# A change to a kernel

A Trainium2 kernel in Tile. Each change is traced through the code before it is run; then its result is given, and at the end why.

## The inputs

From the reference program:

~~~python
D_MODEL = 1024
BATCH = 1
SEQ = 512
DEPTH = 1
SB_HEADS = 16
SB_HEAD_DIM = 64
SB_WIDTH = SB_HEADS * SB_HEAD_DIM
RET_HEADS = 4
RET_QK_DIM = 256
RET_V_DIM = 2 * RET_QK_DIM
RET_QK_WIDTH = RET_HEADS * RET_QK_DIM
RET_V_WIDTH = RET_HEADS * RET_V_DIM
N_BRANCH = 2
BLOCK = 128
D_FF = -(-8 * D_MODEL // (3 * 256)) * 256
ROPE_BASE = 10000.0
EPS = 1e-6
N_MOD = 6
IN_SPLITS = (SB_WIDTH, 2 * SB_WIDTH, 3 * SB_WIDTH,
             3 * SB_WIDTH + RET_QK_WIDTH,
             3 * SB_WIDTH + 2 * RET_QK_WIDTH,
             3 * SB_WIDTH + 2 * RET_QK_WIDTH + RET_V_WIDTH,
             3 * SB_WIDTH + 2 * RET_QK_WIDTH + 2 * RET_V_WIDTH)
IN_WIDTH = 3 * SB_WIDTH + 2 * RET_QK_WIDTH + 2 * RET_V_WIDTH + N_BRANCH * D_MODEL
MEM_LEN = 256
MIX_WIDTH = D_MODEL
GDN_HEADS = 4
GDN_HEAD_DIM = 128
GDN_WIDTH = GDN_HEADS * GDN_HEAD_DIM
CFM_WIDTH = MIX_WIDTH - GDN_WIDTH
GDN_SHORT_CONV = 4
CHUNK = 64
CFM_KERNEL = 31
XATTN_HEADS = 4
D_FF_2 = 2816
FFN_CONV = 3
def setup_inputs(seed=0):
    out = dict(first_inputs(seed))
    for name, value in second_inputs(seed + 1).items():
        if name != "x":
            out[name + "_2"] = value
    return out
def setup_inputs(seed=0):
    import zlib
    import numpy as np
    out = dict(_drawn_inputs(seed))
    spreads = {}
    factors = {'g_norm1': 3.233,
     'b_branch': 8.0,
     'g_norm2': 3.221,
     'cfm_ln_b_2': 4.643,
     'ffn_conv_b_2': 3.966,
     'cfm_dw_b_2': 2.728}
    for name, (base, spread) in spreads.items():
        noise = np.random.default_rng([zlib.crc32(name.encode()), seed]).standard_normal(out[name].shape)
        drawn = base * np.exp(spread * noise) if base else spread * noise
        out[name] = jnp.asarray(drawn.astype(out[name].dtype))
    for name, factor in factors.items():
        out[name] = (out[name] * factor).astype(out[name].dtype)
    return out
~~~

## The kernel

This version passes the check below. Parts that the changes do not touch are left out, as marked.

~~~python
from contextlib import ExitStack, nullcontext
import numpy as np
import concourse.bass as bass
import concourse.tile as tile
from concourse import mybir
F32 = mybir.dt.float32
F32R = mybir.dt.float32r
AF = mybir.ActivationFunctionType
ALU = mybir.AluOpType
PSUM = bass.MemoryType.PSUM
T = 512
D = 1024
# ... lines 13 to 18 left out
PAIR = 'abce'
MTAG='W'
# ... lines 21 to 41 left out
class Stop(Exception):
    pass
def build(tc, I, out, stop=None, dbg=None):
    with ExitStack() as ctx:
        try:
            _build(ctx, tc, I, out, stop, dbg)
        except Stop:
            pass
def _build(ctx, tc, I, out, stop, dbg):
    nc = tc.nc
    V, A, G, PE, SY = nc.vector, nc.scalar, nc.gpsimd, nc.tensor, nc.sync
    class Phase:
        def __init__(self, name, bufs):
            self.cm = tc.tile_pool(name=name, bufs=bufs, reuse_waits="tile")
            self.pool, self.open = self.cm.__enter__(), True
            ctx.callback(self.close)
        def close(self):
            if self.open:
                self.open = False
                self.cm.__exit__(None, None, None)
    def dump(name, parts):
        if dbg is not None:
            dbg(name, parts)
    def stage(name):
        if stop == name:
            raise Stop()
    if True:
        con = ctx.enter_context(tc.tile_pool(name="con", bufs=1))
        wp = ctx.enter_context(tc.tile_pool(name="wp", bufs=3))
# ... lines 71 to 74 left out
        pacc = ctx.enter_context(tc.tile_pool(name="pacc", bufs=4, space=PSUM))
        pw = ctx.enter_context(tc.tile_pool(name="pw", bufs=4, space=PSUM))
        def acc():
            return pacc.tile([128, 512], F32, tag="acc", name="acc")
# ... lines 79 to 93 left out
        def atile(j, lo):
            n = f"a{'l' if lo else 'h'}{j}"
            return ap_.tile([128, 512], F32R, tag=n, name=n)
        def xtile(j):
            return xp.tile([128, 512], F32, tag=f"x{j}", name=f"x{j}")
        def split(hi, lo, src, scale=None):
            if scale is None:
                A.activation(hi, src, AF.Copy)
                V.tensor_tensor(lo, src, f32(hi), ALU.subtract)
            else:
                if isinstance(scale, float):
                    A.activation(hi, src, AF.Copy, scale=scale)
                else:
                    A.activation(hi, src, AF.Identity, scale=scale)
                V.scalar_tensor_tensor(lo, src, scale, f32(hi), ALU.mult, ALU.subtract)
# ... lines 109 to 112 left out
        def piece(W, c, k0, nk, parts=None):
            raw = wp.tile([128, 1024], F32, tag="raw", name="raw")
            n = nk * 256
            SY.dma_start(raw[:, :n], W[c, :, k0 * 256:k0 * 256 + n])
            if parts:
                got = [], []
                for i in range(0, nk, 2):
                    hi, lo = parts.pop(0)(), parts.pop(0)()
# ... lines 121 to 126 left out
            hi = wp.tile([128, 1024], F32R, tag="whi", name="whi")
            lo = wp.tile([128, 1024], F32R, tag="wlo", name="wlo")
# ... lines 129 to 133 left out
        def dense(*a, **kw):
            for _ in dense_steps(*a, **kw):
                pass
        def dense_steps(W, c, acts, evac, k_base=0, tail=False, head=False):
            kt = len(acts)
            n = acts[0][0].shape[-1]
            full, half = slice(0, n), [slice(0, n // 2), slice(n // 2, n)]
            bank = {}
            for sl in (half if tail else [full]):
                for j in range(2):
                    bank[j, sl.start] = acc()
            got = {}
            def mms(k0, nk, sl):
                hi, lo = got[k0]
                for j in range(2):
                    o = bank[j, sl.start if tail else 0][:, sl]
                    for k in range(nk):
                        ah, al = acts[k0 + k]
                        wh, wl = (t[k][:, j * 128:j * 128 + 128] for t in (hi, lo))
                        first, last = k0 + k == 0, k0 + k == kt - 1
                        PE.matmul(o, wh, ah[:, sl], start=first, stop=False)
                        PE.matmul(o, wh, al[:, sl], start=False, stop=False)
                        PE.matmul(o, wl, ah[:, sl], start=False, stop=last)
            pcs = kpieces(kt)
            held = pcs[-2:] if tail or head else []
            for k0, nk in pcs:
                with ahead():
                    got[k0] = piece(W, c, k_base + k0, nk)
                if (k0, nk) not in held:
                    for sl in (half if tail else [full]):
                        mms(k0, nk, sl)
                    yield
            for sl in half if held else []:
                for k0, nk in held:
                    mms(k0, nk, sl)
                if tail:
                    for j in range(2):
                        evac(j, bank[j, sl.start][:, sl], sl)
                yield
            if not tail:
                with ahead():
                    for j in range(2):
                        evac(j, bank[j, 0][:, full], full)
        def dense_pair(W, cs, acts, evacs, parts, tail=False):
            kt = len(acts)
            bank = {(g, j): acc() for g in range(2) for j in range(2)}
            got = [[(k0, *piece(W, c, k0, nk, parts if g else None)) for k0, nk in kpieces(kt)]
                   for g, c in enumerate(cs)]
            for sl in HALVES:
                for g in range(2):
                    for k0, hi, lo in got[g]:
                        for j in range(2):
                            o = bank[g, j][:, sl]
                            for k in range(len(hi)):
                                wh, wl = (t[k][:, j * 128:j * 128 + 128] for t in (hi, lo))
                                ah, al = (a[:, sl] for a in acts[k0 + k])
                                first, last = k0 + k == 0, k0 + k == kt - 1
                                PE.matmul(o, wh, ah, start=first, stop=False)
                                PE.matmul(o, wh, al, start=False, stop=False)
                                PE.matmul(o, wl, ah, start=False, stop=last)
                    if tail:
                        with tc.high_priority(offset=NPRI):
                            for j in range(2):
                                evacs[g](j, bank[g, j][:, sl], sl)
                    elif sl.start:
                        for j in range(2):
                            evacs[g](j, bank[g, j], FULL)
        def dense_tok(W, c, acts, evac):
            kt = len(acts)
            nb = acts[0][0].shape[-1] // 256
            ps = [acc() for _ in range(nb)]
            for k0, nk in kpieces(kt):
                with ahead():
                    hi, lo = piece(W, c, k0, nk)
                for tb in range(2 * nb):
                    o = ps[tb // 2][:, (tb % 2) * 256:(tb % 2) * 256 + 256]
                    for k in range(nk):
                        ah, al = acts[k0 + k]
                        ah, al = ah[:, tb * 128:tb * 128 + 128], al[:, tb * 128:tb * 128 + 128]
                        wh, wl = hi[k], lo[k]
                        first = k0 + k == 0 and tb % 2 == 0
                        last = k0 + k == kt - 1 and tb % 2 == 1
                        PE.matmul(o, ah, wh, start=first, stop=False)
                        PE.matmul(o, ah, wl, start=False, stop=False)
                        PE.matmul(o, al, wh, start=False, stop=last)
# ... lines 219 to 221 left out
        def together(*gens):
            gens = list(gens)
            while gens:
                for g in list(gens):
                    if next(g, 1):
# ... lines 227 to 232 left out
        def tok_sums(sq, sl=FULL):
            ps = ws()
            for b in range((sl.stop - sl.start) // 128):
                o = sl.start + b * 128
                PE.matmul(ps[:, b:b + 1], sq[:, o:o + 128], ones[:, 0:1], start=True, stop=True)
# ... lines 238 to 250 left out
        class SumSq:
            def __init__(self, pool, tag, n=512):
                self.pool, self.tag, self.n, self.acc, self.seen = pool, tag, n, None, set()
            def add(self, src, sl=None, scale=1.0):
                sl = sl or slice(0, self.n)
                if self.acc is None:
                    self.acc = self.pool.tile([128, self.n], F32, tag=self.tag + "a", name=self.tag + "a", bufs=1)
                if not self.seen or (len(self.seen) == 1 and self.seen != {0, 1} and sl.start // 256 not in self.seen
                                     and sl.stop - sl.start < self.n):
                    A.activation(self.acc[:, sl], src, AF.Square, scale=scale)
                else:
                    s = self.pool.tile([128, self.n], F32, tag=self.tag, name=self.tag)
                    A.activation(s[:, sl], src, AF.Square, scale=scale)
                    V.tensor_tensor(self.acc[:, sl], self.acc[:, sl], s[:, sl], ALU.add)
                self.seen |= {0, 1} if sl.stop - sl.start == self.n else {sl.start // 256}
            def inv(self, scale, sl=FULL, mul=None):
                n = (sl.stop - sl.start) // 128
                r = inv_sqrt(tok_sums(self.acc, sl), n, scale)
                if mul is not None:
                    V.tensor_scalar(r[:, :n], r[:, :n], mul, None, ALU.mult)
                return r
            def row(self, scale, sl):
                with tc.high_priority(offset=NPRI):
                    return bcast(self.inv(scale, sl), sl)
        mod = con.tile([128, 48], F32, name="mod")
        msum = con.tile([128, 96], F32, name="msum")
        cr = Phase("cr", 1)
        crep = cr.pool.tile([128, 1024], F32, name="crep")
        def ada(b, bufs, pool=False):
# ... lines 280 to 290 left out
        sb = Phase("sb", 2)
        p = sb.pool
        xs = [xtile(j) for j in range(8)]
        for j in range(8):
            SY.dma_start(xs[j], I["xT"][j * 128:j * 128 + 128, :])
        SY.dma_start(crep, I["crep"])
        neg = p.tile([128, 128], F32, name="neg", bufs=1)
        ss = SumSq(p, "rc")
        for j in range(8):
            ss.add(xs[j])
        th = wp.tile([128, 1024], F32, tag="raw", name="raw")
# ... lines 302 to 304 left out
        A.activation(R, bcast(ss.inv(1.0 / D)), AF.Copy)
        gs = con.tile([128, 8], F32, name="gs")
        h = [(atile(j, 0), atile(j, 1)) for j in range(8)]
        def slots(i):
            return [p.tile([128, 512], F32, tag=f"o{s}{i % 8}", name="ada", bufs=1) for s in "hl"]
        def modulated():
            for j in range(8):
# ... lines 312 to 314 left out
                x = xs[j]
# ... lines 316 to 319 left out
                if j % 4 == 3:
                    yield
        SY.dma_start(neg, I["cst"][:, 128:256])
        def sb_proj(g):
# ... lines 324 to 326 left out
            def ev(dst, nm, scale):
                def f(j, ps, sl):
                    t = (t3(nm + "h"), t3(nm + "l"))
                    split(t[0], t[1], ps, scale)
                    dst.append(t)
                return f
            qk = (I["w_in"], g, h, ev(q, "q", SB_SCALE)), (I["w_in"], 4 + g, h, ev(k, "k", None))
            if g == 0:
                together(modulated(), *(dense_steps(*a) for a in qk))
            else:
                for a in qk:
                    dense(*a)
            def ev_v(j, ps, sl):
                v.append(p.tile([128, 512], F32, tag="v", name="v", bufs=3))
# ... lines 341 to 344 left out
        def sb_attn(g, q, k, v):
            for pr in range(2):
                (qh, ql), (kh, kl) = q[pr], k[pr]
                units = []
                for hh in range(2):
                    units.append([(hh, 3, 0)])
                    units.append([(hh, 2, 0), (hh, 0, 384)])
                units.append([(0, 1, 0), (1, 1, 256)])
                a_at = {}
                for u in units:
                    z = ws()
                    for hh, i, off in u:
                        r = slice(64 * hh, 64 * hh + 64)
# ... lines 358 to 368 left out
                    for hh, i, off in u:
# ... lines 370 to 372 left out
                        a_at[hh, i] = a[:, off:off + w]
# ... lines 374 to 376 left out
                for u in ([(0, 0, 0)], [(0, 1, 0), (0, 3, 384)], [(1, 0, 0)], [(1, 1, 0), (1, 3, 384)],
                          [(0, 2, 0), (1, 2, 256)]):
                    ps = ws()
                    for hh, j, off in u:
                        for i in range(j, 4):
                            PE.transpose(ps[:, off + (i - j) * 128:off + (i - j) * 128 + 128],
                                         a_at[hh, i][:, j * 128:j * 128 + 128], idn)
                    t = p.tile([128, 512], F32, tag="at", name="at", bufs=5)
                    A.activation(t, ps, AF.Copy)
                    for hh, j, off in u:
                        at[hh, j] = t[:, off:off + 512 - 128 * j]
                ps = ws()
                for j in range(4):
                    for hh in range(2):
                        c = (j % 2) * 256 + pr * 128 + 64 * hh
                        PE.matmul(ps[64 * hh:64 * hh + 64, j * 128:512], v[j // 2][:, c:c + 64], at[hh, j],
                                  start=j == 0, stop=j == 3)
                split(*osb[2 * g + pr], ps)
        lo_eng[0] = G
        nxt = sb_proj(0)
        osb = [tuple(p.tile([128, 512], F32R, tag=f"o{s}{j}", name=f"o{s}{j}", bufs=1) for s in "hl")
# ... lines 398 to 404 left out
        dump("osb", [f32(t[0]) for t in osb])
        stage("sb")
        mg = [xtile(j) for j in range(8)]
        for c in range(4):
            def ev_g(j, ps, sl):
                A.activation(mg[2 * c + j], ps, AF.Identity, bias=par("bbr", 2 * c + j))
            dense(I["w_in"], 36 + c, h, ev_g)
        lo_eng[0] = V
        boost[0] = 0
        with tc.issue_after(last_exp[0].ins):
            for m in mg:
                A.activation(m, m, AF.Sigmoid)
        for c in range(4):
            def ev_m(j, ps, sl):
                m = mg[2 * c + j]
                V.tensor_tensor(m, ps, m, ALU.mult)
            dense(I["w_proj_sb"], c, osb, ev_m)
        sb.close()
        dump("msb", mg)
        stage("msb")
        rt = Phase("rt", 2)
        p = rt.pool
        cs = p.tile([128, 512], F32, name="cs", bufs=1)
        SY.dma_start(cs, I["rot"][0])
# ... lines 429 to 431 left out
        def rot_evac(dst, nm):
            got = {}
            def f(j, ps, sl):
# ... lines 435 to 437 left out
                for s in range(2):
                    t1 = p.tile([128, 512], F32, tag="t1", name="t1")
                    t2 = p.tile([128, 512], F32, tag="t2", name="t2")
                    V.tensor_tensor(t1, got[0], sn if s else cs, ALU.mult)
                    V.tensor_tensor(t2, got[1], cs if s else sn, ALU.mult)
                    V.tensor_tensor(t1, t1, t2, ALU.add if s else ALU.subtract)
                    t = (p.tile([128, 512], F32R, tag=f"{nm}h{s}", name=f"{nm}h{s}", bufs=1),
                         p.tile([128, 512], F32R, tag=f"{nm}l{s}", name=f"{nm}l{s}", bufs=1))
                    split(t[0], t[1], t1)
                    dst.append(t)
            return f
        def ret_qk(hd):
            q, k = [], []
            dense(I["w_in"], 12 + hd, h, rot_evac(q, "q"))
            dense(I["w_in"], 16 + hd, h, rot_evac(k, "k"))
            return q, k
        qk = ret_qk(0)
        for hd in range(4):
# ... lines 456 to 459 left out
            for c in range(2):
                def ev_v(b, ps, sl):
                    t = (p.tile([128, 512], F32R, tag=f"vh{c}{b}", name=f"vh{c}{b}", bufs=1),
                         p.tile([128, 512], F32R, tag=f"vl{c}{b}", name=f"vl{c}{b}", bufs=1))
                    split(t[0], t[1], ps)
# ... lines 465 to 467 left out
            for j in range(4):
# ... lines 469 to 473 left out
                s = p.tile([128, 512], F32, tag="t1", name="t1")
# ... lines 475 to 477 left out
                split(t[0], t[1], s[:, :n])
                st.append(t)
            ss = SumSq(p, "t2")
            o = []
            for e in range(4):
# ... lines 483 to 489 left out
                ss.add(t)
                o.append(t)
            R = bcast(ss.inv(1.0 / 512))
# ... lines 493 to 495 left out
            def ev_gate(j, ps, sl):
                e = len(og)
                sg = p.tile([128, 512], F32, tag="t1", name="t1")
# ... lines 499 to 502 left out
                split(t[0], t[1], sg)
                og.append(t)
            for c in range(2):
                dense(I["w_in"], 28 + 2 * hd + c, h, ev_gate)
            if hd < 3:
                qk = ret_qk(hd + 1)
            if hd == 0:
                dump("og0", [f32(t[0]) for t in og])
            for c in range(4):
# ... lines 512 to 517 left out
                dense(I["w_proj_ret"], c, og, ev_r, k_base=4 * hd)
            for b in range(8):
                w = wp.tile([128, 1024], F32, tag="raw", name="raw")
                ada(16 + 8 * hd + b, (w[:, :512], w[:, 512:]))
        dump("ar", ar)
        stage("ret")
        for c in range(4):
            def ev_b(j, ps, sl):
                m = mg[2 * c + j]
                t = p.tile([128, 512], F32, tag="t1", name="t1")
                A.activation(t, ps, AF.Sigmoid, bias=par("bbr", 8 + 2 * c + j))
                V.tensor_tensor(t, t, ar[2 * c + j], ALU.mult)
                V.tensor_tensor(m, m, t, ALU.add)
            dense(I["w_in"], 40 + c, h, ev_b)
        dump("mg", mg)
        ms = [(atile(j, 0), atile(j, 1)) for j in range(8)]
        for j in range(8):
            split(ms[j][0], ms[j][1], mg[j])
        rt.close()
        cr.close()
        ff = Phase("ff", 2)
        p = ff.pool
        def mem_tiles():
            mt = []
            for i in range(2):
                m = wp.tile([128, 1024], F32, tag="raw", name="raw")
                SY.dma_start(m, I["memT"][:, i * 1024:i * 1024 + 1024])
                mt += [m[:, j * 256:j * 256 + 256] for j in range(4)]
            return mt
        xs = [xtile(j) for j in range(8)]
        for j in range(8):
            SY.dma_start(xs[j], I["xT"][j * 128:j * 128 + 128, :])
        ss = SumSq(p, "sq")
        def hid_parts(i):
            return [lambda n=f"h{s}{i + j}": p.tile([128, 512], F32R, tag=n, name=n, bufs=1)
                    for j in range(4) for s in "hl"]
        ev2 = []
        for c in range(4):
            def ev_x(j, ps, sl, c=c):
                x = xs[2 * c + j][:, sl]
                V.scalar_tensor_tensor(x, ps, mod[:, 16 + 2 * c + j:17 + 2 * c + j], x, ALU.mult, ALU.add)
                ss.add(x, sl)
            if 'a' in PAIR and c >= 2:
                ev2.append(ev_x)
                if c == 3:
                    dense_pair(I["w_out"], (2, 3), ms, ev2, hid_parts(10), tail=True)
            else:
                dense(I["w_out"], c, ms, ev_x, tail=c == 3)
        dump("x2", xs)
        stage("x2")
        gs2 = con.tile([128, 8], F32, name="gs2")
        V.scalar_tensor_tensor(gs2, mod[:, 32:40], 1.0, par("g2", 0, 8), ALU.add, ALU.mult)
        h = [(atile(j, 0), atile(j, 1)) for j in range(8)]
        for sl in HALVES:
            R = ss.row(1.0 / D, sl)
            for j in range(8):
                t = p.tile([128, 256], F32, tag="tn", name="tn", bufs=5)
                V.tensor_tensor(t, xs[j][:, sl], R, ALU.mult)
                A.activation(t, t, AF.Identity, scale=gs2[:, j:j + 1], bias=mod[:, 24 + j:25 + j])
                A.activation(h[j][0][:, sl], t, AF.Copy)
                (G if j % 2 else V).tensor_tensor(h[j][1][:, sl], t, f32(h[j][0][:, sl]), ALU.subtract)
        hid = []
        rmem = con.tile([128, 2], F32, name="rmem")
        def mem_norm():
            ss = SumSq(p, "sq", 256)
            for m in mem_tiles():
                ss.add(m)
            V.tensor_copy(rmem, ss.inv(1.0 / D, HALVES[0])[:, 0:2])
        for c in range(11):
            sgs = []
            if c == 6:
                mem_norm()
            def ev_a(j, ps, sl):
                sg = p.tile([128, 512], F32, tag="t1", name="t1")
                A.activation(sg, ps, AF.Silu)
                sgs.append(sg)
            def ev_u(j, ps, sl):
                sg = sgs[j]
                V.tensor_tensor(sg, sg, ps, ALU.mult)
                i = 2 * c + j
                t = (p.tile([128, 512], F32R, tag=f"hh{i}", name=f"hh{i}", bufs=1),
                     p.tile([128, 512], F32R, tag=f"hl{i}", name=f"hl{i}", bufs=1))
                split(t[0], t[1], sg)
                hid.append(t)
            if 'b' in PAIR and c == 0:
                dense_pair(I["w_ffn_in"], (0, 11), h, (ev_a, ev_u), hid_parts(14))
                continue
            dense(I["w_ffn_in"], c, h, ev_a, head=c == 0)
            dense(I["w_ffn_in"], 11 + c, h, ev_u)
        ss = SumSq(p, "sq")
        s2 = SumSq(p, "sr")
        gg = con.tile([128, 8], F32, name="gg")
        V.tensor_tensor(gg, par("gf", 0, 8), par("ng", 0, 8), ALU.mult)
        h = [(atile(j, 0), atile(j, 1)) for j in range(8)]
        for c in range(4):
            def ev_x(j, ps, sl):
                i = 2 * c + j
                x = xs[i][:, sl]
                V.scalar_tensor_tensor(x, ps, mod[:, 40 + i:41 + i], x, ALU.mult, ALU.add)
                split(h[i][0][:, sl], h[i][1][:, sl], x, gg[:, i:i + 1])
                ss.add(x, sl)
                s2.add(x, sl, scale=par("gf", i))
            dense(I["w_ffn_out"], c, hid, ev_x, tail=c == 3)
        dump("x3", xs)
        p1, p2 = tok_sums(ss.acc), tok_sums(s2.acc)
# ... lines 623 to 633 left out
        q0 = dense_steps(I["w_in_2"], 0, h, lambda *a: q0_evac[0](*a), head=True)
        for _ in range(2):
            next(q0)
# ... lines 637 to 639 left out
        for j in range(8):
            V.scalar_tensor_tensor(xs[j], xs[j], par("gf", j), R, ALU.mult, ALU.mult)
        dump("xf", xs)
        spill = dr.tile([D, T], F32, name="spill")
        for j in range(8):
            SY.dma_start(spill[j * 128:j * 128 + 128, :], xs[j])
        ff.close()
        stage("xf")
        gd = Phase("gd", 2)
        p = gd.pool
# ... lines 650 to 662 left out
        split(w8h, w8l, w8)
# ... lines 664 to 676 left out
        av, bv, t1, t2 = s16("av"), s16("bv"), s16("t1"), s16("t2")
# ... lines 678 to 681 left out
        A.activation(t1, av, AF.Abs)
        A.activation(t1, t1, AF.Exp, scale=-1.0)
        A.activation(t1, t1, AF.Ln, bias=1.0)
        V.scalar_tensor_tensor(t1, av, 0.0, t1, ALU.max, ALU.add)
        gl_ = s16("gl_")
        V.scalar_tensor_tensor(hn(gl_), hn(t1), -1.0, ea.unsqueeze(2).to_broadcast([128, 4, 4]), ALU.mult, ALU.mult)
        beta = s16("beta")
        V.tensor_scalar(t1, bv, 0.0, None, ALU.min)
        A.activation(t1, t1, AF.Exp)
# ... lines 691 to 694 left out
        V.tensor_tensor(beta, t1, t2, ALU.mult)
# ... lines 696 to 705 left out
        def qkv_proj(grp, store):
            def ev(j, ps, sl):
# ... lines 708 to 723 left out
            if grp == 0:
                q0_evac[0] = ev
                together(q0)
            else:
                dense(I["w_in_2"], grp, h, ev)
        ogd = {}
        def gdn_head(hd, q, k, v):
# ... lines 731 to 738 left out
            for s, t in enumerate((q, k)):
                sq = tmp("Dm")
                A.activation(sq, t, AF.Square)
                for n in range(4):
                    PE.matmul(ps[:, s * 4 + n:s * 4 + n + 1], sq[:, n * 128:n * 128 + 128], ones[:, 0:1],
# ... lines 744 to 753 left out
            yield
            gcb = bcast(gc[:, cols])
            dec, ex = tmp("dec"), tmp("Dm")
            A.activation(ex, gcb, AF.Exp)
            for n in range(4):
                V.tensor_scalar(dec[:, n * 128:n * 128 + 128], gcb[:, n * 128:n * 128 + 128], col(gc, n), 0.0,
                                ALU.subtract, ALU.min)
            A.activation(dec, dec, AF.Exp)
            G.tensor_tensor(c4(dec), c4(dec), mcau.unsqueeze(1).to_broadcast([128, 4, 128]), ALU.mult)
            yield
# ... lines 764 to 768 left out
            ke, kdt, vr = tmp("ke", 4), tmp("kdt", 4), tmp("vr", 4)
            for n in range(4):
                sl = slice(n * 128, n * 128 + 128)
                A.activation(ke[:, sl], kt[:, sl], AF.Copy, scale=col(negc, n))
                A.activation(kdt[:, sl], kt[:, sl], AF.Copy, scale=kdr[:, n:n + 1])
                A.activation(vr[:, sl], vt[:, sl], AF.Copy, scale=rv[:, n:n + 1])
            yield
# ... lines 776 to 781 left out
            for n in range(4):
                sl = slice(n * 128, n * 128 + 128)
                V.scalar_tensor_tensor(U[:, sl], g1[:, sl], br2[:, n:n + 1], dec[:, sl], ALU.mult, ALU.mult)
                V.scalar_tensor_tensor(AT[:, sl], g2[:, sl], rk[:, n:n + 1], dec[:, sl], ALU.mult, ALU.mult)
            G.tensor_tensor(q, ex, q, ALU.mult)
            qe = q
            yield
# ... lines 789 to 795 left out
            yield
            if not first:
# ... lines 798 to 807 left out
                for c in range(15, 0, -1):
# ... lines 809 to 811 left out
                    pair["last"] = V.tensor_tensor(wb[:, 0:c, c:16], wb[:, 0:c, c:16], t, ALU.subtract)
# ... lines 813 to 815 left out
            yield
            W, Tt = tmp("W", 4), tmp("dec")
            wv = pair[hd // 2][:, hd % 2 * 4:hd % 2 * 4 + 4, :].unsqueeze(2).to_broadcast([128, 4, 8, 16])
            V.tensor_tensor(W.rearrange("p (n b c) -> p n b c", n=4, b=8), wv,
                            mblk.rearrange("p (b c) -> p b c", b=8).unsqueeze(1).to_broadcast([128, 4, 8, 16]), ALU.mult)
            ps = ws()
            for n in range(4):
                sl = slice(n * 128, n * 128 + 128)
                PE.transpose(ps[:, sl], W[:, sl], idn)
            A.activation(Tt, ps, AF.Copy)
            for lv in range(4, 7):
                yield
# ... lines 828 to 835 left out
                yield
                ps = ws()
                for n in range(4):
                    sl = slice(n * 128, n * 128 + 128)
                    PE.matmul(ps[:, sl], Y[:, sl], W[:, sl], start=True, stop=True)
                V.tensor_tensor(W, W, ps, ALU.subtract)
                if lv < 6:
                    ps = ws()
                    for n in range(4):
                        sl = slice(n * 128, n * 128 + 128)
                        PE.transpose(ps[:, sl], W[:, sl], idn)
                    A.activation(Tt, ps, AF.Copy)
            yield
            ps, ps2 = ws(), ws()
            for n in range(4):
                sl = slice(n * 128, n * 128 + 128)
                PE.matmul(ps[:, sl], W[:, sl], vr[:, sl], start=True, stop=True)
                PE.matmul(ps2[:, sl], ke[:, sl], W[:, sl], start=True, stop=True)
            u, tk = vr, ke
# ... lines 855 to 858 left out
            o = ke
            S = None
            for n in range(4):
# ... lines 862 to 870 left out
                if n < 3:
                    ps = ws()
                    PE.matmul(ps[:, 0:128], kdt[:, sl], vn, start=True, stop=True)
# ... lines 874 to 884 left out
                yield
            sq = tmp("Dm")
            A.activation(sq, o, AF.Square)
            ps = tok_sums(sq)
# ... lines 889 to 898 left out
        def rounds(pairs, n=99):
            with tc.high_priority(offset=GPRI):
# ... lines 901 to 903 left out
                for _ in range(n):
                    for i in pairs:
                        gens[i] = [g for g in gens[i] if not next(g, 1)]
# ... lines 907 to 909 left out
        def cfm(c):
            hold = {}
            def ev(j, ps, sl):
# ... lines 913 to 917 left out
                th = p.tile([128, 512], F32, tag="ct", name="ct")
# ... lines 919 to 924 left out
                cv.append((y, ci))
            dense(I["w_in_2"], 8 + c, h, ev)
# ... lines 927 to 932 left out
        def taps_after(c):
            with tc.issue_after(pair["last"].ins):
                taps(c)
        sg = {}
        def gates(c):
            def ev(j, ps, sl):
# ... lines 939 to 944 left out
            dense(I["w_in_2"], 6 + c, h, ev)
        mh = []
        kvd = dr.tile([8, 128, 512], F32, name="kvd")
        def memory():
# ... lines 949 to 954 left out
            for j, m in enumerate(mt):
                V.scalar_tensor_tensor(m, m, par("gmem", j), R, ALU.mult, ALU.mult)
                t = atile(j, 0)
                split(t[:, :256], t[:, 256:], m)
                mh.append((t[:, :256], t[:, 256:]))
        def keys(c):
            kvt = p.tile([128, 512], F32, tag="cy", name="kvt")
            dense(I["xa_w_kv"], c, mh, lambda j, ps, sl: A.activation(kvt[:, j * 256:j * 256 + 256], ps, AF.Copy))
# ... lines 963 to 965 left out
            dense_tok(I["xa_w_kv"], 4 + c, mh, lambda b, ps, sl: A.activation(kvt, ps, AF.Copy))
            SY.dma_start(kvd[4 + c], kvt)
        def gated(i):
            for hd in (2 * i, 2 * i + 1):
                G.tensor_tensor(sg[hd], ogd[hd], sg[hd], ALU.mult)
        steps = {"q": lambda c: qkv_proj(c, store), "h": lambda i: rounds([i]),
                 "p": lambda i: rounds([i // 10], i % 10), "x": lambda n: rounds([0, 1], n), "c": cfm, "g": gates, "f": gated,
                 "m": lambda c: memory(), "t": taps, "T": taps_after, "k": keys, "v": values}
        for st in ORDER.split():
            steps[st[0]](int(st[1:]))
        ogd = sg
        ho = [None] * 8
        def put(j, src):
            ho[j] = (atile(j, 0), atile(j, 1))
            split(ho[j][0], ho[j][1], src, 0.5)
        dump("cv", cv)
        sa = p.tile([128, 512], F32, tag="cy", name="cy")
        V.tensor_tensor(sa, cv[0], cv[1], ALU.add)
        V.tensor_tensor(sa, sa, cv[2], ALU.add)
        V.tensor_tensor(sa, sa, cv[3], ALU.add)
        mu = p.tile([128, 4], F32, name="mu", bufs=1)
        V.tensor_scalar(mu, tok_sums(sa)[:, :4], 1.0 / 512, None, ALU.mult)
        M = bcast(mu)
        ss = SumSq(p, "ct")
        for j in range(4):
            V.tensor_tensor(cv[j], cv[j], M, ALU.subtract)
            ss.add(cv[j])
        R = bcast(ss.inv(1.0 / 512))
        lgh = p.tile([128, 8], F32, name="lgh", bufs=1)
        V.tensor_scalar(lgh, par("lng", 0, 8), 0.5, None, ALU.mult)
        for j in range(4):
            V.tensor_tensor(cv[j], cv[j], R, ALU.mult)
            th = p.tile([128, 512], F32, tag="cy", name="cy")
            A.activation(th, cv[j], AF.Tanh, scale=lgh[:, j:j + 1], bias=lgh[:, 4 + j:5 + j])
            V.tensor_scalar(cv[j], cv[j], par("lng", j), par("lnb", j), ALU.mult, ALU.add)
            V.scalar_tensor_tensor(cv[j], th, 1.0, cv[j], ALU.add, ALU.mult)
        for j in range(4):
            put(j, ogd[j])
        for j in range(4):
            put(4 + j, cv[j])
        gd.close()
        km = Phase("km", 2)
        p = km.pool
        xs = [xtile(j) for j in range(8)]
        for j in range(8):
            SY.dma_start(xs[j], spill[j * 128:j * 128 + 128, :])
        ss = SumSq(p, "ct")
        ys = [None] * 8
        ev2 = []
        def held_parts(tags):
            return [lambda n=n: p.tile([128, 512], F32R, tag=n, name=n) for n in tags]
        for c in range(4):
            def ev(j, ps, sl, c=c):
                i = 2 * c + j
                if sl.start == 0:
                    ys[i] = p.tile([128, 512], F32, tag=f"ys{i}", name="ys", bufs=1)
                ss.add(ps, sl)
                A.activation(ys[i][:, sl], ps, AF.Identity, scale=par("ng", 8 + i))
            if 'c' in PAIR and c >= 2:
                ev2.append(ev)
                if c == 3:
                    dense_pair(I["w_out_2"], (2, 3), ho, ev2, held_parts([f"wp{i}" for i in range(8)]), tail=True)
            else:
                dense(I["w_out_2"], c, ho, ev, tail=c == 3)
        dump("y1", ys)
        def norm_add(ss, ys, s_next, g_next, mul=None):
            hs = [(atile(j, 0), atile(j, 1)) for j in range(8)]
            for sl in HALVES:
                R = ss.row(1.0 / D, sl)
                with tc.high_priority(offset=MPRI):
                    for j in range(8):
                        x, y = xs[j][:, sl], ys[j][:, sl]
                        V.tensor_tensor(y, y, R, ALU.mult)
                        (G if GADD[j] else V).tensor_tensor(x, x, y, ALU.add)
                        split(hs[j][0][:, sl], hs[j][1][:, sl], x, par("ng", g_next * 8 + j))
                for j in range(8):
                    s_next.add(xs[j][:, sl], sl)
            for sl in HALVES:
                A.activation(R0[:, sl], bcast(s_next.inv(1.0 / D, sl, mul), sl), AF.Copy)
            return hs
        h = norm_add(ss, ys, SumSq(p, "ct"), 2, 1.0 / 16)
        km.close()
        lo_eng[0] = V
        dump("h1", xs)
        stage("h1")
        xa = Phase("xa", 2)
        p = xa.pool
        ot = []
        q_of = [[] for _ in range(4)]
        def q_evac(hd):
            def ev(j, ps, sl):
                t = p.tile([128, 512], F32, tag="t1", name="t1")
                V.tensor_tensor(t, ps, R0, ALU.mult)
                s = (p.tile([128, 512], F32R, tag=f"qh{j}", name="qh"), p.tile([128, 512], F32R, tag=f"ql{j}", name="ql"))
                split(s[0], s[1], t)
                q_of[hd].append(s)
            return ev
        if 'd' in PAIR:
            dense_pair(I["xa_w_q"], (0, 1), h, (q_evac(0), q_evac(1)),
                       [lambda n=f"o{a}{i}": p.tile([128, 512], F32R, tag=n, name=n, bufs=1)
                        for i in range(4, 8) for a in "hl"])
        for hd in range(4):
            q = q_of[hd]
            if not q:
                dense(I["xa_w_q"], hd, h, q_evac(hd), head=hd == 0)
            khl, vhl = ([p.tile([128, 512], F32R, tag=nm + s, name=nm + s) for s in "hl"] for nm in ("xk", "xv"))
            for hl, i in ((khl, hd), (vhl, 4 + hd)):
                raw = p.tile([128, 512], F32, tag="kvr", name="kvr")
                SY.dma_start(raw, kvd[i])
                split(hl[0], hl[1], raw)
            pt = [ws(), ws()]
            pe = []
            for b in range(2):
# ... lines 1079 to 1097 left out
                pe.append(e)
            ph = []
            for m in range(2):
# ... lines 1101 to 1104 left out
                split(s[0], s[1], pt[m])
                ph.append(s)
            for d in range(2):
# ... lines 1108 to 1111 left out
                i = len(ot)
                s = tuple(p.tile([128, 512], F32R, tag=f"o{a}{i}", name=f"o{a}{i}", bufs=1) for a in "hl")
                split(s[0], s[1], ps)
                ot.append(s)
        ss = SumSq(p, "t1")
        ev2 = []
        for c in range(4):
            def ev(j, ps, sl, c=c):
                i = 2 * c + j
                if sl.start == 0:
                    ys[i] = p.tile([128, 512], F32, tag=f"ys{i}", name="ys", bufs=1)
                ss.add(ps, sl)
                A.activation(ys[i][:, sl], ps, AF.Identity, scale=par("ng", 24 + i))
            if 'e' in PAIR and c >= 2:
                ev2.append(ev)
                if c == 3:
                    dense_pair(I["xa_w_o"], (2, 3), ot, ev2,
                               held_parts([f"x{a}{b}" for a in "kv" for b in "hl"] * 2), tail=True)
            else:
                dense(I["xa_w_o"], c, ot, ev, tail=c == 3)
        dump("y2", ys)
        h = norm_add(ss, ys, SumSq(p, "t1"), 4)
        xa.close()
        dump("h2", xs)
        stage("h2")
        ff = Phase("f2", 2)
        p = ff.pool
        hid = []
        for c in range(11):
            sgs = []
            def conv(ps, i, nm):
                ci = p.tile([128, 514], F32, tag="ci", name="ci")
                G.memset(ci[:, 0:2], 0.0)
                V.tensor_tensor(ci[:, 2:514], ps, R0, ALU.mult)
                y = p.tile([128, 512], F32, tag=nm, name=nm)
                A.activation(y, ci[:, 2:514], AF.Identity, scale=par("fcw", 88 + i), bias=par("fcb", i))
                for k in range(2):
                    V.scalar_tensor_tensor(y, ci[:, k:k + 512], par("fcw", k * 44 + i), y, ALU.mult, ALU.add)
                return y
            def ev_a(j, ps, sl):
                y = conv(ps, 2 * c + j, "ya")
                A.activation(y, y, AF.Silu)
                sgs.append(y)
            def ev_u(j, ps, sl):
                i = 2 * c + j
                y = conv(ps, 22 + i, "yb")
                V.tensor_tensor(y, y, sgs[j], ALU.mult)
                t = tuple(p.tile([128, 512], F32R, tag=f"h{s}{i}", name=f"h{s}{i}", bufs=1) for s in "hl")
                split(t[0], t[1], y)
                hid.append(t)
            if 'f' in PAIR and c == 0:
                dense_pair(I["ffn_w_up"], (0, 11), h, (ev_a, ev_u),
                           [lambda n=f"h{s}{14 + j}": p.tile([128, 512], F32R, tag=n, name=n, bufs=1)
                            for j in range(4) for s in "hl"])
                continue
            dense(I["ffn_w_up"], c, h, ev_a, head=c == 0)
            dense(I["ffn_w_up"], 11 + c, h, ev_u)
        ss = SumSq(p, "ya")
        ys = [f32(atile(j, 0)) for j in range(8)]
        for c in range(4):
            def ev(j, ps, sl):
                i = 2 * c + j
                ss.add(ps, sl)
                A.activation(ys[i][:, sl], ps, AF.Identity, scale=par("ng", 40 + i))
            dense(I["ffn_w_down"], c, hid, ev, tail=c == 3)
        for sl in HALVES:
            R = ss.row(1.0 / D, sl)
            Rs = p.tile([128, 512], F32, tag="ya", name="Rs")[:, sl]
            A.activation(Rs, R, AF.Copy)
            for j in range(8):
                x, y = xs[j][:, sl], ys[j][:, sl]
                E = G if FADD[j] else V
                E.tensor_tensor(y, y, Rs if FADD[j] else R, ALU.mult)
                E.tensor_tensor(x, x, y, ALU.add)
                SY.dma_start(out[j * 128:j * 128 + 128, sl], x)
        ff.close()
def _constants():
    f = np.float32
    i = np.arange(128)
    r, c = i[:, None], i[None, :]
    cst = [np.eye(128), np.where(c < r, 0.0, -1e30), (r <= c), (r <= c)]
    for lv in range(4, 7):
        b = 1 << lv
        cst.append((r // (2 * b) == c // (2 * b)) & (r % (2 * b) < b) & (c % (2 * b) >= b))
    cst.append(r // 16 == c // 16)
# ... lines 1197 to 1209 left out
def _layout(inp):
# ... lines 1211 to 1222 left out
    for n, m in (("w_in", "w_in"), ("w_proj_sb", "w_proj_sb"), ("w_proj_ret", "w_proj_ret"), ("w_out", "w_out"),
                 ("w_ffn_in", "w_ffn_in"), ("w_ffn_out", "w_ffn_out"), ("w_out_2", "w_out_2"),
                 ("xa_w_q", "xa_w_q_2"), ("xa_w_kv", "xa_w_kv_2"), ("xa_w_o", "xa_w_o_2"),
                 ("ffn_w_up", "ffn_w_up_2"), ("ffn_w_down", "ffn_w_down_2")):
# ... lines 1227 to 1237 left out
    I = {k: nc.dram_tensor(k, v.shape, mybir.dt.from_np(v.dtype), kind="ExternalInput").ap()
         for k, v in arrays.items()}
# ... lines 1240 to 1244 left out
~~~

## The check

Each version is built for the chip and then run in the instruction-level simulator with its race detector on. The run must end, and the outputs must be finite and agree with the reference within bounds. A version can fail by a data race, a semaphore race, a deadlock, NaN or inf, wrong values, a read of memory that it has not written, or a refusal by the build. The simulator fills memory that was never written with NaN and refuses most reads of bytes that still belong to an earlier tile. Tile gives a tile its slot at its first write; tiles of one tag take their slots in the order in which the code first writes them, while other ready work may be reordered; a deadlock over slots is found when the kernel is built. The race detector takes semaphore waits and drains, with what follows from them, as order. Queue order serves between TensorE's matmuls and transposes, except in the row-tile case below; on another engine it does not order a compute instruction's write after an earlier compute instruction's read, whatever the distance. It also counts as data races, when nothing orders them, two engines on one PSUM bank and 32-partition quadrant, reads included; two matmuls from different row tiles of one tiling mode into one bank and quadrant; and two Pool instructions in which different Q7 cores both read or both write the same 16 partitions, the cores being counted from each operand's start partition. A wait on an engine's compute instruction covers its earlier compute instructions. Most reads of SBUF or PSUM bytes last written under another tensor's name are refused, padding included.

## Change 1, to the kernel above

~~~diff
--- before.py
+++ after.py
@@ -174,7 +174,10 @@
                 with ahead():
                     for j in range(2):
                         evac(j, bank[j, 0][:, full], full)
-        def dense_pair(W, cs, acts, evacs, parts, tail=False):
+        def dense_pair(*a, **kw):
+            for _ in pair_steps(*a, **kw):
+                pass
+        def pair_steps(W, cs, acts, evacs, parts, tail=False):
             kt = len(acts)
             bank = {(g, j): acc() for g in range(2) for j in range(2)}
             got = [[(k0, *piece(W, c, k0, nk, parts if g else None)) for k0, nk in kpieces(kt)]
@@ -198,6 +201,7 @@
                     elif sl.start:
                         for j in range(2):
                             evacs[g](j, bank[g, j], FULL)
+                yield
         def dense_tok(W, c, acts, evac):
             kt = len(acts)
             nb = acts[0][0].shape[-1] // 256
@@ -530,13 +534,18 @@
                 V.tensor_tensor(m, m, t, ALU.add)
             dense(I["w_in"], 40 + c, h, ev_b)
         dump("mg", mg)
-        ms = [(atile(j, 0), atile(j, 1)) for j in range(8)]
-        for j in range(8):
-            split(ms[j][0], ms[j][1], mg[j])
         rt.close()
         cr.close()
         ff = Phase("ff", 2)
         p = ff.pool
+        def hid_tile(i):
+            return tuple(p.tile([128, 512], F32R, tag=f"h{s}{i}", name=f"h{s}{i}", bufs=1) for s in "hl")
+        def hid_parts(i):
+            return [lambda n=f"h{s}{i + j}": p.tile([128, 512], F32R, tag=n, name=n, bufs=1)
+                    for j in range(4) for s in "hl"]
+        ms = [hid_tile(j) for j in range(8)]
+        for j in range(8):
+            split(ms[j][0], ms[j][1], mg[j])
         def mem_tiles():
             mt = []
             for i in range(2):
@@ -548,27 +557,21 @@
         for j in range(8):
             SY.dma_start(xs[j], I["xT"][j * 128:j * 128 + 128, :])
         ss = SumSq(p, "sq")
-        def hid_parts(i):
-            return [lambda n=f"h{s}{i + j}": p.tile([128, 512], F32R, tag=n, name=n, bufs=1)
-                    for j in range(4) for s in "hl"]
         ev2 = []
         for c in range(4):
             def ev_x(j, ps, sl, c=c):
                 x = xs[2 * c + j][:, sl]
                 V.scalar_tensor_tensor(x, ps, mod[:, 16 + 2 * c + j:17 + 2 * c + j], x, ALU.mult, ALU.add)
                 ss.add(x, sl)
-            if 'a' in PAIR and c >= 2:
-                ev2.append(ev_x)
-                if c == 3:
-                    dense_pair(I["w_out"], (2, 3), ms, ev2, hid_parts(10), tail=True)
-            else:
-                dense(I["w_out"], c, ms, ev_x, tail=c == 3)
-        dump("x2", xs)
-        stage("x2")
+            ev2.append(ev_x)
+            if c < 2:
+                dense(I["w_out"], c, ms, ev_x)
+        last = pair_steps(I["w_out"], (2, 3), ms, ev2[2:], hid_parts(10), tail=True)
         gs2 = con.tile([128, 8], F32, name="gs2")
         V.scalar_tensor_tensor(gs2, mod[:, 32:40], 1.0, par("g2", 0, 8), ALU.add, ALU.mult)
         h = [(atile(j, 0), atile(j, 1)) for j in range(8)]
         for sl in HALVES:
+            next(last)
             R = ss.row(1.0 / D, sl)
             for j in range(8):
                 t = p.tile([128, 256], F32, tag="tn", name="tn", bufs=5)
@@ -595,8 +598,7 @@
                 sg = sgs[j]
                 V.tensor_tensor(sg, sg, ps, ALU.mult)
                 i = 2 * c + j
-                t = (p.tile([128, 512], F32R, tag=f"hh{i}", name=f"hh{i}", bufs=1),
-                     p.tile([128, 512], F32R, tag=f"hl{i}", name=f"hl{i}", bufs=1))
+                t = hid_tile(i)
                 split(t[0], t[1], sg)
                 hid.append(t)
             if 'b' in PAIR and c == 0:
@@ -975,8 +977,10 @@
             steps[st[0]](int(st[1:]))
         ogd = sg
         ho = [None] * 8
+        def slot(tag, dt=F32):
+            return p.tile([128, 512], dt, tag=tag, name=tag, bufs=4)
         def put(j, src):
-            ho[j] = (atile(j, 0), atile(j, 1))
+            ho[j] = [slot(t, F32R) for t in (("sv", "vr"), ("sq", "kdt"))[j // 4]]
             split(ho[j][0], ho[j][1], src, 0.5)
         dump("cv", cv)
         sa = p.tile([128, 512], F32, tag="cy", name="cy")
@@ -1003,9 +1007,6 @@
             put(j, ogd[j])
         for j in range(4):
             put(4 + j, cv[j])
-        gd.close()
-        km = Phase("km", 2)
-        p = km.pool
         xs = [xtile(j) for j in range(8)]
         for j in range(8):
             SY.dma_start(xs[j], spill[j * 128:j * 128 + 128, :])
@@ -1018,19 +1019,17 @@
             def ev(j, ps, sl, c=c):
                 i = 2 * c + j
                 if sl.start == 0:
-                    ys[i] = p.tile([128, 512], F32, tag=f"ys{i}", name="ys", bufs=1)
+                    ys[i] = slot(("sk", "ke")[i // 4])
                 ss.add(ps, sl)
                 A.activation(ys[i][:, sl], ps, AF.Identity, scale=par("ng", 8 + i))
-            if 'c' in PAIR and c >= 2:
-                ev2.append(ev)
-                if c == 3:
-                    dense_pair(I["w_out_2"], (2, 3), ho, ev2, held_parts([f"wp{i}" for i in range(8)]), tail=True)
-            else:
-                dense(I["w_out_2"], c, ho, ev, tail=c == 3)
-        dump("y1", ys)
-        def norm_add(ss, ys, s_next, g_next, mul=None):
+            ev2.append(ev)
+            if c < 2:
+                dense(I["w_out_2"], c, ho, ev)
+        last = pair_steps(I["w_out_2"], (2, 3), ho, ev2[2:], [lambda t=t: slot(t, F32R) for t in ("W", "dec") * 4], tail=True)
+        def norm_add(last, ss, ys, s_next, g_next, mul=None):
             hs = [(atile(j, 0), atile(j, 1)) for j in range(8)]
             for sl in HALVES:
+                next(last)
                 R = ss.row(1.0 / D, sl)
                 with tc.high_priority(offset=MPRI):
                     for j in range(8):
@@ -1043,8 +1042,8 @@
             for sl in HALVES:
                 A.activation(R0[:, sl], bcast(s_next.inv(1.0 / D, sl, mul), sl), AF.Copy)
             return hs
-        h = norm_add(ss, ys, SumSq(p, "ct"), 2, 1.0 / 16)
-        km.close()
+        h = norm_add(last, ss, ys, SumSq(p, "ct"), 2, 1.0 / 16)
+        gd.close()
         lo_eng[0] = V
         dump("h1", xs)
         stage("h1")
@@ -1122,15 +1121,12 @@
                     ys[i] = p.tile([128, 512], F32, tag=f"ys{i}", name="ys", bufs=1)
                 ss.add(ps, sl)
                 A.activation(ys[i][:, sl], ps, AF.Identity, scale=par("ng", 24 + i))
-            if 'e' in PAIR and c >= 2:
-                ev2.append(ev)
-                if c == 3:
-                    dense_pair(I["xa_w_o"], (2, 3), ot, ev2,
-                               held_parts([f"x{a}{b}" for a in "kv" for b in "hl"] * 2), tail=True)
-            else:
-                dense(I["xa_w_o"], c, ot, ev, tail=c == 3)
-        dump("y2", ys)
-        h = norm_add(ss, ys, SumSq(p, "t1"), 4)
+            ev2.append(ev)
+            if c < 2:
+                dense(I["xa_w_o"], c, ot, ev)
+        last = pair_steps(I["xa_w_o"], (2, 3), ot, ev2[2:],
+                          held_parts([f"x{a}{b}" for a in "kv" for b in "hl"] * 2), tail=True)
+        h = norm_add(last, ss, ys, SumSq(p, "t1"), 4)
         xa.close()
         dump("h2", xs)
         stage("h2")
@@ -1156,13 +1152,12 @@
                 i = 2 * c + j
                 y = conv(ps, 22 + i, "yb")
                 V.tensor_tensor(y, y, sgs[j], ALU.mult)
-                t = tuple(p.tile([128, 512], F32R, tag=f"h{s}{i}", name=f"h{s}{i}", bufs=1) for s in "hl")
+                t = hid_tile(i)
                 split(t[0], t[1], y)
                 hid.append(t)
             if 'f' in PAIR and c == 0:
                 dense_pair(I["ffn_w_up"], (0, 11), h, (ev_a, ev_u),
-                           [lambda n=f"h{s}{14 + j}": p.tile([128, 512], F32R, tag=n, name=n, bufs=1)
-                            for j in range(4) for s in "hl"])
+                           hid_parts(14))
                 continue
             dense(I["ffn_w_up"], c, h, ev_a, head=c == 0)
             dense(I["ffn_w_up"], 11 + c, h, ev_u)
~~~

### Trace

1. The diff in order.
- `dense_pair` becomes a wrapper over the generator `pair_steps`, which yields after each half. It holds 4 `acc` banks.
- `ms` leaves the `atile` tags for `hh0..7`/`hl0..7` in pool `ff`. `hid_tile` and `hid_parts` are defined earlier.
- The w_out tail becomes `last`, advanced once per half inside the norm loop.
- `ho` moves to tags `sv`, `vr`, `sq`, `kdt`. `ys` moves to `sk`, `ke`. The held weights move to `W`, `dec`. Phase `km` goes and `gd` stays open.
- `norm_add` takes `last` and calls `next(last)` in each half, for w_out_2 and for xa_w_o.
- `f2` uses `hid_tile` and `hid_parts`.

2. Generator counts. The added `yield` sits in the `for sl in HALVES` body, so there are two yields. The two `next(last)` calls run the first and second half completely, evacuations included. Nothing remains after the second yield. Closes.

3. Late-bound names. Do the evacuation closures see the right objects? `ev_x` and `ev` carry `c=c`, and `ev2[2:]` holds those for c=2 and c=3. The outer `ss`, `xs` and `ys` are not rebound between the creation of `last` and its second advance. In `norm_add`, the parameters `ss` and `ys` are the same objects as the outer ones. Rebinding `h` is harmless, since `pair_steps` received `ms`, `ho` or `ot`. `hid_tile` reads `p` at call time, and `p = ff.pool` is set again for `f2`. Closes.

4. `ms` in `hh0..7`. The parts are `hid_parts(10)`, tags h10..h13, disjoint from 0..7. The next pair takes 14..17. `ev_u` for c=0 first writes `hh0` after all w_out matmuls in program order, and those do not depend on `hid`. The new `h` takes `atile` slots whose last readers are the w_in matmuls, so half 0 of `h` does not wait on half 1 of w_out. `mg` is read by the splits before `xs` takes the x tags. Closes.

5. The first norm loop with `last`. Half 0: `next(last)` adds xs[4..7][:, 0:256] to `ss.acc`, and `ss.row` reads columns 0..255. Half 1: the same for 256..511. Only one `SumSq` is live, tags `sqa` and `sq`; `mem_norm` builds another only at c == 6, after both advances. Tag `tn` has 5 slots, each released by the writes to `h`. The four `acc` banks stay with the pair, and nothing between the halves asks for `acc`. No cycle here.

6. `ho` and `ys` in `gd`. Tag counts: `ho[0..3]` put 4 tiles each in `sv` and `vr`, and `ho[4..7]` put 4 each in `sq` and `kdt`. `ys[0..3]` take 4 in `sk`, and `ys[4..7]` take 4 in `ke`. Eight held parts take 4 in `W` and 4 in `dec`. Each matches `bufs=4`. The definitions of `tmp` and `store` are left out, so a space total cannot be formed.

7. `norm_add` now interleaves two accumulators. The call is `norm_add(last, ss, ys, SumSq(p, "ct"), 2, 1.0 / 16)` with `ss = SumSq(p, "ct")`. Both therefore put `acc` in tag `cta` with `bufs=1`, and both put scratch `s` in tag `ct`. Scratch names no `bufs`, so it takes the 2 of `Phase("gd", 2)`.

8. Was sharing `cta` already a wait before the change? Old half 0 ended with `s_next.add`, whose first write needs the `cta` slot. The slot came free once `ss.row` of half 1 had read `ss.acc`. That read needed no `ct` tile, because all `ss.add` calls were finished. It was ready work and could go ahead, so the old order had a way out.

9. The new order, by hand.
- Half 0, `next(last)`: `ss.add(ps, sl)` in the evacuations for ys[4..7], half 0. `seen` is already {0, 1} from the two full-width chunks, so each add takes a `ct` scratch tile and then runs `V.tensor_tensor(self.acc...)`. These finish.
- `ss.row` half 0, then `xs` updates for j = 0..7.
- `s_next.add`, j=0: `A.activation(self.acc[:, sl], ...)`, first write of the second `cta` tile. It must wait for the release of `ss.acc`.
- `s_next.add`, j=1: `seen` is {0} and `sl.start // 256` is 0, so the else branch runs. Scratch tile one takes a `ct` slot. Its add needs `s_next.acc`, not yet written.
- j=2: scratch tile two takes the other `ct` slot. Its add waits likewise.
- j=3..7: five more `ct` tiles queue.
- Half 1, `next(last)`: `ss.add(ps, sl)` for four evacuations, each needing a `ct` tile for `A.activation(s[:, sl], ...)`, then an add into `ss.acc`.

10. Can the half 1 scratch tiles overtake? Tiles of one tag are first written in code order, so the four half 1 tiles stand behind seven of `s_next`. `tc.high_priority` around the evacuations changes priority, not that order. The two slots are released only by adds into `s_next.acc`; that tile waits for `ss.acc` to be released; `ss.acc` has the half 1 adds among its accessors; those adds need `ct` slots. The cycle is closed.

11. Does a free `ct` slot at the start break it? At most 2 slots exist, and 7 `s_next` scratch tiles must be written first, of which none can be freed before `s_next.acc` exists. Every schedule is caught. Nor can `s_next.acc` go first: it would need the single `cta` slot while `ss.acc` still has half 1 writes and the `tok_sums` read ahead.

12. The xa stage. `ss = SumSq(p, "t1")` and `SumSq(p, "t1")` share `t1a` with one slot, and `t1` has the 2 of `Phase("xa", 2)`. The same cycle is met there. The w_out stage of step 5 has no second accumulator and escapes.

13. The remaining places. In `f2`, `hid_tile(i)` and `hid_parts(14)` give the same tags as before. New operands are SBUF tiles on the same engines as before, and GpSimd still gets no PSUM operand in the printed lines.

14. Weighing. The slot cycle between `ct` and `cta` in `norm_add` is certain under any ordering and is found when the kernel is built, before any value or race can be judged. The unseen sizes in `gd` leave a smaller possibility of a space refusal. The forecast is a deadlock over slots.

Verdict before the run: it deadlocks (chance of passing: 4 in 100).

### Result

The version deadlocked.

~~~text
DeadlockException: Deadlock detected!
Tile cta_13263 (needed by I-13264, InstActivation from kernel.py::264) is waiting for a slot of tag 'cta' (without tag= or offset=, a tile's tag is its name) of pool 'gd' (bufs=1); all of that tag's slots are held by cta_12973.
Tile ct_13271 (needed by I-13272, InstActivation from kernel.py::267) is waiting for a slot of tag 'ct' (without tag= or offset=, a tile's tag is its name) of pool 'gd' (bufs=2); all of that tag's slots are held by ct_13265, ct_13268.
Tile whi_13744 (needed by I-13746, InstActivation from kernel.py::129) is waiting for a slot of tag 'whi' (without tag= or offset=, a tile's tag is its name) of pool 'wp' (bufs=3); all of that tag's slots are held by whi_13494, whi_13500, whi_13714.
Tile acc_13490 (needed by I-13504, InstMatmult from kernel.py::154) is waiting for a slot of tag 'acc' (without tag= or offset=, a tile's tag is its name) of pool 'pacc' (bufs=4); all of that tag's slots are held by acc_13069, acc_13070, acc_13071, acc_13072.
Tile raw_14056 (needed by I-14057, InstDMACopy from kernel.py::116) is waiting for a slot of tag 'raw' (without tag= or offset=, a tile's tag is its name) of pool 'wp' (bufs=3); all of that tag's slots are held by raw_13742, raw_13884, raw_13914.
If the tiles on a line above must be live at the same time, raise bufs= for their tag or give some of them another tag.
  line 1236, in kernel: with tile.TileContext(nc) as tc:
~~~

## Trying a fix

Steps 9 to 12 found it: cta_13263 is `s_next.acc`, cta_12973 is `ss.acc`, ct_13265 and ct_13268 are stranded scratch. A repair can give `s_next.acc` another slot; idle `cy` and, for xa, `kvr` serve without new space.

~~~diff
--- before.py
+++ after.py
@@ -1043,5 +1043,7 @@
                 A.activation(R0[:, sl], bcast(s_next.inv(1.0 / D, sl, mul), sl), AF.Copy)
             return hs
-        h = norm_add(last, ss, ys, SumSq(p, "ct"), 2, 1.0 / 16)
+        s2 = SumSq(p, "ct")
+        s2.acc = p.tile([128, 512], F32, tag="cy", name="cy")
+        h = norm_add(last, ss, ys, s2, 2, 1.0 / 16)
         gd.close()
         lo_eng[0] = V
@@ -1127,5 +1129,7 @@
         last = pair_steps(I["xa_w_o"], (2, 3), ot, ev2[2:],
                           held_parts([f"x{a}{b}" for a in "kv" for b in "hl"] * 2), tail=True)
-        h = norm_add(last, ss, ys, SumSq(p, "t1"), 4)
+        s2 = SumSq(p, "t1")
+        s2.acc = p.tile([128, 512], F32, tag="kvr", name="kvr")
+        h = norm_add(last, ss, ys, s2, 4)
         xa.close()
         dump("h2", xs)
~~~

With its own slot, `s_next.acc` is written in half 0, so the scratch adds of `s_next` run and free both slots for half 1. The last printed users of `cy` and `kvr` are finished by then, and no tag is added, so these lines leave the space total alone. The remaining risk is a left-out holder of those tags, or a later fault that the deadlock hid; both look small. Chance of passing: 83 in 100.

The patched version passed the check.

The run confirms that the two `acc` lines clear the deadlock and that no fault or space refusal was hidden behind it; the patched version was not run on a chip. For the check the patch cures the fault: both accumulators can be live, `next(last)` keeps its place in each half, and no order is added. It gives up only a spare `cy` and a spare `kvr` slot. No run tested the `kvr` hunk alone.

## Why change 1 failed

The check's stated rule decides it: tiles of one tag are first written in code order, so half 1's scratch cannot overtake the seven tiles of `s_next`. Before the change every `ss.add` preceded `norm_add`, and half 1's `ss.row` takes no scratch in its printed lines, so it could free the shared accumulator slot. One accumulator slot more in each of the two stages is enough; the scratch tag may stay shared.

On a chip. The build stops while the instructions are being ordered, so no program exists and nothing reaches a chip.

The trace in hindsight. The forecast was right, and steps 9 and 10 decided it. Step 8 leans on the bodies of `inv_sqrt` and `bcast`, which are left out; the passing kernel before the change supports it. Step 12's second cycle, on `t1a` and `t1` in the xa stage, follows from the code but is not named by the message and was not run by itself; the patched version separates those accumulators too. Step 6's space doubt is settled: the patched version keeps the change's tags in `gd`, and it passed.

To carry over. When the code interleaves the uses of two accumulators, as by advancing a generator, and they share a one-slot accumulator tag and a small scratch tag, write out the first writes in code order and check whether the older accumulator still needs scratch after the newer one has queued its own.
